# A change to a kernel

A Trainium2 kernel in Tile. Each change is traced through the code before it is run; then its result is given, and at the end why.

## The inputs

From the reference program:

~~~python
D_MODEL = 2048
BATCH = 1
SEQ = 512
DEPTH = 1
D_MIX = D_MODEL
D_CONV = D_MIX // 2
CONV_WIDTH = 3
N_HEADS = 8
HEAD_DIM = 128
D_ATTN = N_HEADS * HEAD_DIM
N_KV_HEADS = 2
GQA_GROUP = N_HEADS // N_KV_HEADS
D_KV = N_KV_HEADS * HEAD_DIM
N_BRANCH = 3
CMP_LEN = 32
CMP_STRIDE = 16
CMP_HIDDEN = 256
SLC_LEN = 64
N_SLC = 16
WINDOW = 512
Q_BLOCK = 128
ROPE_THETA = 10000.0
D_FF = 4 * D_MODEL
EPS = 1e-6
FORCE_BONUS = 1e4
D_IN = 3 * D_CONV + D_ATTN + 2 * N_BRANCH * D_KV + N_BRANCH * N_HEADS
kernel_name = "hybrid_shortconv_nsa_adaln_block"
_drawn_inputs = setup_inputs
def setup_inputs(seed: int = 0) -> dict:
    key = jax.random.key(seed)
    ks = jax.random.split(key, 24)
    f32 = jnp.float32
    def nrm(k, shape, s):
        return jax.random.normal(k, shape, f32) * s
    L = DEPTH
    return {
        "x": nrm(ks[0], (BATCH, SEQ, D_MODEL), 1.0),
        "c": nrm(ks[1], (BATCH, D_MODEL), 1.0),
        "w_ada": nrm(ks[2], (L, D_MODEL, 6 * D_MODEL), 0.5 * D_MODEL ** -0.5),
        "b_ada": nrm(ks[3], (L, 6 * D_MODEL), 0.02),
        "norm1_g": 1.0 + nrm(ks[4], (L, D_MODEL), 0.02),
        "w_in": nrm(ks[5], (L, D_MODEL, D_IN), D_MODEL ** -0.5),
        "conv_w": nrm(ks[6], (L, CONV_WIDTH, D_CONV), CONV_WIDTH ** -0.5),
        "conv_b": nrm(ks[7], (L, D_CONV), 0.02),
        "cmp_pe_k": nrm(ks[8], (L, CMP_LEN, HEAD_DIM), 0.1),
        "cmp_pe_v": nrm(ks[9], (L, CMP_LEN, HEAD_DIM), 0.1),
        "cmp_w1_k": nrm(ks[10], (L, CMP_LEN * HEAD_DIM, CMP_HIDDEN), (CMP_LEN * HEAD_DIM) ** -0.5),
        "cmp_w2_k": nrm(ks[11], (L, CMP_HIDDEN, HEAD_DIM), CMP_HIDDEN ** -0.5),
        "cmp_w1_v": nrm(ks[12], (L, CMP_LEN * HEAD_DIM, CMP_HIDDEN), (CMP_LEN * HEAD_DIM) ** -0.5),
        "cmp_w2_v": nrm(ks[13], (L, CMP_HIDDEN, HEAD_DIM), CMP_HIDDEN ** -0.5),
        "gnorm_conv_g": 1.0 + nrm(ks[14], (L, D_CONV), 0.02),
        "gnorm_attn_g": 1.0 + nrm(ks[15], (L, D_ATTN), 0.02),
        "w_out": nrm(ks[16], (L, D_MIX, D_MODEL), D_MIX ** -0.5),
        "norm2_g": 1.0 + nrm(ks[17], (L, D_MODEL), 0.02),
        "w_ff1": nrm(ks[18], (L, D_MODEL, D_FF), D_MODEL ** -0.5),
        "w_ff2": nrm(ks[19], (L, D_FF, D_MODEL), D_FF ** -0.5),
        "normf_g": 1.0 + nrm(ks[20], (D_MODEL,), 0.02),
    }
def setup_inputs(seed=0):
    import zlib
    import numpy as np
    out = dict(_drawn_inputs(seed))
    spreads = {}
    factors = {'norm1_g': 7.133,
     'conv_b': 191.53,
     'cmp_pe_k': 8.0,
     'cmp_pe_v': 13.234,
     'gnorm_conv_g': 112.316,
     'gnorm_attn_g': 109.901,
     'norm2_g': 18.091,
     'normf_g': 24.011}
    for name, (base, spread) in spreads.items():
        noise = np.random.default_rng([zlib.crc32(name.encode()), seed]).standard_normal(out[name].shape)
        drawn = base * np.exp(spread * noise) if base else spread * noise
        out[name] = __import__('jax').numpy.asarray(drawn.astype(out[name].dtype))
    for name, factor in factors.items():
        out[name] = (out[name] * factor).astype(out[name].dtype)
    return out
~~~

## The kernel

This version passes the check below. Parts that the changes do not touch are left out, as marked.

~~~python
import math
from contextlib import ExitStack
import concourse.bass as bass
import concourse.tile as tile
from concourse import mybir
from concourse._compat import with_exitstack
F32 = mybir.dt.float32
F32R = mybir.dt.float32r
BF16 = mybir.dt.bfloat16
AF = mybir.ActivationFunctionType
OP = mybir.AluOpType
AX = mybir.AxisListType
P = 128
T = 512
D = 2048
NK = D // P
HD = 128
NG = 2
NR = 4
NQ = T // P
NCMP = (T - 32) // 16 + 1
EPS = 1e-6
NEG = -1e30
SCALE = HD ** -0.5
BLOB = 1072
SLOT = 1032
NMAIN = 29
NSIDE = 7
# ... lines 29 to 32 left out
C_COS, C_SIN, C_ID, C_MASK, C_CMASK, C_ROW, C_END = 0, 512, 1024, 1152, 1280, 1408, 1409
M_SH1, M_SC1, M_G1, M_SH2, M_SC2, M_G2 = range(6)
class LazyWeights:
    def __init__(self, make, src, first):
        self.make, self.src, self.first, self.got = make, src, first, {}
    def __getitem__(self, i):
        if i not in self.got:
            self.got[i] = self.make(self.src[self.first + i])
        return self.got[i]
@with_exitstack
def hybrid_layer(ctx: ExitStack, tc: tile.TileContext, a, out):
    nc = tc.nc
    PSUM = bass.MemoryType.PSUM
    consts = ctx.enter_context(tc.tile_pool(name="consts", bufs=1))
    small = ctx.enter_context(tc.tile_pool(name="small", bufs=4))
    stage = ctx.enter_context(tc.tile_pool(name="stage", bufs=2))
    mainp = ctx.enter_context(tc.tile_pool(name="mainp", bufs=NMAIN))
    def slot(dtype=F32, name="m"):
        return mainp.tile([P, SLOT], dtype, name=name, tag="m")
    def pair(dtype=F32, name="m"):
        return slot(dtype, name)[:, :2 * T].rearrange("p (a b) -> p a b", a=2)
    def temp(shape=(P, T), dtype=F32, name="t"):
        return small.tile(list(shape), dtype, name=name, tag="t", bufs=5)
    def accum(name="sacc"):
        return small.tile([P, T], F32, name=name, tag="acc2k", bufs=2)
    def load(src, cols=1024):
        raw = stage.tile([P, BLOB], F32, name="raw", bufs=3)
        nc.sync.dma_start(out=raw[:, :cols], in_=src)
        return raw
    def weights(src, cols=1024, spare=False):
        raw = load(src, cols)
        if spare:
            wh, wl = slot(F32R, name="swh"), slot(F32R, name="swl")
        else:
            wh = stage.tile([P, BLOB], F32R, name="wh")
            wl = stage.tile([P, BLOB], F32R, name="wl")
        nc.scalar.activation(wh[:, :cols], raw[:, :cols], AF.Copy)
        nc.vector.tensor_tensor(out=wl[:, :cols], in0=raw[:, :cols], in1=wh[:, :cols].bitcast(F32),
                                op=OP.subtract)
        return wh, wl
    def split(dst, src):
        nc.scalar.activation(dst[:, 0], src, AF.Copy)
        nc.vector.tensor_tensor(out=dst[:, 1], in0=src, in1=dst[:, 0].bitcast(F32), op=OP.subtract)
    def mm3(ps, lh, ll, rh, rl, start, stop):
        nc.tensor.matmul(ps, lh, rh, start=start, stop=False)
        nc.tensor.matmul(ps, lh, rl, start=False, stop=False)
        nc.tensor.matmul(ps, ll, rh, start=False, stop=stop)
    cs = [pair(name="cs") for _ in range(2)]
    for i in range(2):
        src = a["c"][:, i * 1024:(i + 1) * 1024]
        nc.sync.dma_start(out=cs[i].rearrange("p a b -> p (a b)"),
                          in_=bass.AP(tensor=src.tensor, offset=src.offset, ap=[[0, P], [1, 1024]]))
    vec = consts.tile([P, V_END], F32, name="vec")
    nc.sync.dma_start(out=vec, in_=a["vec"][:, :V_END])
    xs = []
    for i in range(NK // 2):
        x2 = pair(name="x2")
        nc.sync.dma_start(out=x2, in_=a["xt"][i])
        xs.append(x2)
    cst = consts.tile([P, C_END - C_ID], F32, name="cst")
    nc.sync.dma_start(out=cst, in_=a["cst"][:, C_ID:])
    ident = cst[:, :P]
    cmask = cst[:, C_CMASK - C_ID:C_ROW - C_ID].rearrange("p (b n) -> p b n", b=NQ)
    rowv = cst[:, C_ROW - C_ID:]
    ident_r = consts.tile([P, P], F32R, name="ident_r")
    mask_r = consts.tile([P, P], F32R, name="mask_r")
    rot = pair(name="rot")
    cos, sin = rot[:, 0], rot[:, 1]
    ones = consts.tile([P, P], F32, name="ones")
    nc.vector.memset(ones, 1.0)
    eps = consts.tile([P, 1], F32, name="eps")
    nc.vector.memset(eps, EPS)
    mod = consts.tile([P, 96], F32, name="mod")
    aff = consts.tile([P, 2 * NK], F32, name="aff")
# ... lines 107 to 111 left out
    nc.scalar.activation(small.tile([P, 1], F32, name="junk"), eps, AF.Sqrt)
    def ada(n, early=False):
        acc = small.tile([P, 2], F32, name="acc")
# ... lines 115 to 124 left out
        nc.vector.scalar_tensor_tensor(out=mod[:, n:n + 1], in0=acc[:, 0:1], scalar=acc[:, 1:2],
                                       in1=vec[:, V_BADA + n:V_BADA + n + 1], op0=OP.add, op1=OP.add)
    def col(which, k):
        return mod[:, which * NK + k:which * NK + k + 1]
    def row_norm(bank, square, width, dst, t0=0, t1=NQ):
        total = bank()
        for t in range(t0, t1):
            nc.tensor.matmul(total[:, t:t + 1], square[:, t * P:(t + 1) * P], ones[:, 0:1],
                             start=True, stop=True)
        row_bcast(bank, total[:, t0:t1], width, dst[:, t0 * P:t1 * P])
    def row_bcast(bank, total, width, dst):
        n = total.shape[-1]
        rs = small.tile([P, NQ], F32, name="rs")[:, :n]
        nc.scalar.activation(rs, total, AF.Sqrt, scale=1.0 / width, bias=eps)
        nc.vector.reciprocal(rs, rs)
        dg = temp([P, NQ, P], name="dg")[:, :n]
        nc.vector.tensor_tensor(out=dg, in0=ident[:, None, :].to_broadcast([P, n, P]),
                                in1=rs[:, :, None].to_broadcast([P, n, P]), op=OP.mult)
        ps = bank()
        nc.tensor.matmul(ps[:, :n * P], ones, dg.rearrange("p a b -> p (a b)"), start=True, stop=True)
        nc.scalar.activation(dst, ps[:, :n * P], AF.Copy)
    def modulated(dst, x, k, which, sh):
        t = temp(name="tmod")[:, :x.shape[-1]]
        nc.scalar.activation(t, x, AF.Identity, scale=aff[:, which * NK + k:which * NK + k + 1],
                             bias=col(sh, k))
        split(dst, t)
    def scale_col(which, k, sc, g):
        nc.vector.scalar_tensor_tensor(out=aff[:, which * NK + k:which * NK + k + 1], in0=col(sc, k),
                                       scalar=1.0, in1=vec[:, g + k:g + k + 1], op0=OP.add, op1=OP.mult)
    proj = ExitStack()
    side = proj.enter_context(tc.tile_pool(name="side", bufs=NSIDE, reuse_waits="tile"))
    psp = proj.enter_context(tc.tile_pool(name="psp", bufs=8, space=PSUM))
    def bank():
        return psp.tile([P, T], F32, name="ps")
# ... lines 159 to 167 left out
    row_norm(bank, sx[:, 0], D, rb)
    def outer(ps, k, src, first, last, per=8, cut=0):
        wh, wl = weights(src)
        for n in range(per):
            s = slice((cut * per + n) * P, (cut * per + n + 1) * P)
            mm3(ps[n], wh[:, s], wl[:, s], hs[k][:, 0], hs[k][:, 1], first, last)
# ... lines 174 to 176 left out
    todo += [M_G1 * NK + k for k in range(NK)] + [w * NK + k for k in range(NK) for w in (M_SC2, M_SH2)] \
        + [M_G2 * NK + k for k in range(NK)]
    def more_ada(n, early=True):
        for _ in range(min(n, len(todo))):
            ada(todo.pop(0), early)
    for half in range(2):
        for grp in range(2):
            ps = [bank() for _ in range(8)]
            for k in range(8 * half, 8 * half + 8):
                if grp == 0:
# ... lines 187 to 194 left out
                    h = side.tile([P, 2, T], F32R, name="h") if k < NSIDE else pair(F32R, name="h_m")
# ... lines 196 to 200 left out
            for n in range(8):
                if half == 0:
                    if n % 2 == 0:
                        pp = pair(name="part")
                    part[grp, n] = pp[:, n % 2]
                    nc.scalar.activation(part[grp, n], ps[n], AF.Copy)
                else:
                    nc.vector.tensor_tensor(out=part[grp, n], in0=ps[n], in1=part[grp, n], op=OP.add)
        if half == 0:
            nc.scalar.activation(ident_r, ident, AF.Copy)
            nc.scalar.activation(mask_r, cst[:, C_MASK - C_ID:C_CMASK - C_ID], AF.Copy)
            nc.sync.dma_start(out=rot, in_=a["cst"][:, C_COS:C_ID].rearrange("p (a b) -> p a b", a=2))
    def rope(dst, ps):
        t = pair(name="rt")
        nc.vector.tensor_tensor(out=t[:, 0], in0=ps, in1=cos, op=OP.mult)
        nc.vector.tensor_tensor(out=t[0:64, 1], in0=ps[64:128], in1=sin[64:128], op=OP.mult)
        nc.vector.tensor_tensor(out=t[64:128, 1], in0=ps[0:64], in1=sin[0:64], op=OP.mult)
        nc.vector.tensor_tensor(out=dst, in0=t[:, 0], in1=t[:, 1], op=OP.add)
    def rope_split(dst, ps, scale):
        t = temp(name="rs2")
        rope(t, ps)
        nc.scalar.activation(dst[:, 0], t, AF.Copy, scale=scale)
        nc.vector.scalar_tensor_tensor(out=dst[:, 1], in0=t, scalar=scale, in1=dst[:, 0].bitcast(F32),
                                       op0=OP.mult, op1=OP.subtract)
    kc = pair(name="kc")
    vc = [part[0, 2], part[0, 3]]
    for g in range(NG):
        rope(kc[:, g], part[0, g])
    kwin = [pair(F32R, name="kwin") for _ in range(NG)]
    kslc = [consts.tile([P, 2, 32 + T], F32R, name=f"kslc{g}") for g in range(NG)]
    for g in range(NG):
        rope_split(kslc[g][:, :, 32:], part[0, 4 + g], 1.0)
        rope_split(kwin[g], part[0, 6 + g], 1.0)
    background = []
    def tick():
        if background:
            try:
                next(background[0])
            except StopIteration:
                background.pop(0)
    def project(src, tiles):
        ps = bank()
        for half in range(2):
            wh, wl = weights(src(half))
            for j in range(8):
                k = half * 8 + j
                s = slice(j * P, (j + 1) * P)
                mm3(ps, wh[:, s], wl[:, s], tiles[k][:, 0], tiles[k][:, 1], k == 0, k == NK - 1)
            tick()
            more_ada(1)
        return ps
    vcmp = consts.tile([P, NG, 2, P], F32R, name="vcmp")
    cw2 = pair(name="cw2").rearrange("p a b -> p (a b)")[:, :576]
    nc.sync.dma_start(out=cw2, in_=a["vec"][:, V_END:])
    def compress(which, src):
        pe = cw2[:, which * 32:which * 32 + 32]
        w2 = [cw2[:, 64 + (which * 2 + i) * P:64 + (which * 2 + i + 1) * P] for i in range(2)]
        parts = []
        for hf in range(2):
# ... lines 260 to 275 left out
        pc = bank()
# ... lines 277 to 291 left out
        nc.scalar.activation(tt, tt, AF.Tanh, scale=math.sqrt(2.0 / math.pi))
# ... lines 293 to 318 left out
    sacc = None
    for j in range(8):
# ... lines 321 to 323 left out
        got = []
# ... lines 325 to 337 left out
        nc.scalar.activation(z, v, AF.Identity, scale=cw[2], bias=vec[:, V_CB + j:V_CB + j + 1])
# ... lines 339 to 345 left out
        else:
            sq = temp(name="sq")
            nc.scalar.activation(sq, y, AF.Square)
            nc.vector.tensor_tensor(out=sacc, in0=sacc, in1=sq, op=OP.add)
    while background:
        tick()
    rc = accum("rc")
    row_norm(bank, sacc, 1024, rc)
    gates = consts.tile([P, NQ, NG, NR, 3], F32, name="gates")
    vv = {}
    for g in range(NG):
        pv = [bank() for _ in range(NQ)]
        for blk in range(4):
            wh, wl = weights(a["w_v"][g * 4 + blk], BLOB)
# ... lines 360 to 379 left out
    def head(n):
        q = pair(F32R, name="q")
        rope_split(q, raws[n], SCALE)
        qs.append(q)
    def mixed(j):
        y = ys[j // 2][:, j % 2]
        nc.vector.scalar_tensor_tensor(out=y, in0=y, scalar=vec[:, V_GC + j:V_GC + j + 1], in1=rc,
                                       op0=OP.mult, op1=OP.mult)
        m = pair(F32R, name="mix")
        split(m, y)
        mix.append(m)
    def between():
        for n in range(NR):
            head(n)
            yield
        for j in range(8):
            mixed(j)
            if j % 2:
                yield
# ... lines 399 to 422 left out
    pa = att.enter_context(tc.tile_pool(name="pa", bufs=8, reuse_waits="tile"))
    psw = att.enter_context(tc.tile_pool(name="psw", bufs=2, space=PSUM, reuse_waits="tile"))
    pss = att.enter_context(tc.tile_pool(name="pss", bufs=3, space=PSUM, reuse_waits="tile"))
    pst = att.enter_context(tc.tile_pool(name="pst", bufs=2, space=PSUM, reuse_waits="tile"))
    psv = att.enter_context(tc.tile_pool(name="psv", bufs=1, space=PSUM, reuse_waits="tile"))
    ssq = consts.tile([P, NG, NQ], F32, name="ssq")
    x1 = []
    def out_conv(m):
        if m % 2 == 0:
            x1.append(pair(name="x1"))
            out_conv.x = load(a["xt"][m // 2].rearrange("p a b -> p (a b)"))
        ps = psw.tile([P, T], F32, name="pw")
        wh, wl = weights(a["w_oc"][m])
        for k in range(8):
            s = slice(k * P, (k + 1) * P)
            mm3(ps, wh[:, s], wl[:, s], mix[k][:, 0], mix[k][:, 1], k == 0, k == 7)
        nc.vector.scalar_tensor_tensor(out=x1[m // 2][:, m % 2], in0=ps, scalar=col(M_G1, m),
                                       in1=out_conv.x[:, (m % 2) * T:(m % 2 + 1) * T],
                                       op0=OP.mult, op1=OP.add)
    def attention(g, qb):
        L = (qb + 1) * P
        qc = slice(qb * P, (qb + 1) * P)
        probs = {}
        pcx = small.tile([P, NR + 3, 32], F32, name="pc", bufs=2)
        nc.vector.memset(pcx[:, NR:], 0.0)
        pc = pcx[:, :NR]
        cm = cmask[:, qb]
        for b in (1, 2):
            kt = kslc[g] if b == 1 else kwin[g]
# ... lines 452 to 454 left out
            nm = small.tile([P, NR], F32, name="nm")
            sm = small.tile([P, NR], F32, name="sm")
            cf = small.tile([P, NR], F32, name="cf")
            for r in range(NR):
                q = qs[g * NR + r]
                s = pss.tile([P, T], F32, name="s")
# ... lines 461 to 466 left out
                p = pa.tile([P, T], F32, name="p")
# ... lines 468 to 477 left out
        if L == T:
            s = pss.tile([P, T], F32, name="s")
# ... lines 480 to 485 left out
        nm = small.tile([P, NR], F32, name="nm")
        sm = small.tile([P, NR], F32, name="sm")
        cf = small.tile([P, NR], F32, name="cf")
# ... lines 489 to 499 left out
        pv = psv.tile([P, T], F32, name="pv")
        for b in (1, 2):
            for kb in range(qb + 1):
                pt = pst.tile([P, T], F32, name="pt")
                for r in range(NR):
                    nc.tensor.transpose(pt[:, r * P:(r + 1) * P], probs[b, r][:, kb * P:(kb + 1) * P], ident)
                tt = pa.tile([P, 2, T], F32R, name="tt", bufs=3)
# ... lines 507 to 509 left out
            if b == 1:
                pt = pst.tile([P, T], F32, name="pt")
# ... lines 512 to 514 left out
                tt = pa.tile([P, 2, T], F32R, name="tt", bufs=3)
                split(tt, pt)
                mm3(pv, vcmp[:, g, 0], vcmp[:, g, 1], tt[:, 0], tt[:, 1], False, False)
        sq = temp(name="sq")
        nc.scalar.activation(sq, pv, AF.Square)
        for r in range(NR):
            nc.scalar.activation(ya[g * NR + r][:, qc], pv[:, r * P:(r + 1) * P], AF.Copy)
        sr = small.tile([P, P], F32, name="sr", bufs=1)
        nc.vector.tensor_reduce(out=sr, in_=sq.rearrange("p (r t) -> p t r", r=NR), axis=AX.X, op=OP.add)
        st = pst.tile([P, T], F32, name="pt")
        nc.tensor.matmul(st[:, 0:1], sr, ones[:, 0:1], start=True, stop=True)
        nc.vector.tensor_copy(ssq[:, g, qb:qb + 1], st[:, 0:1])
    for m in range(2):
        out_conv(m)
# ... lines 529 to 542 left out
    tot = small.tile([P, NQ], F32, name="tot")
    nc.vector.tensor_tensor(out=tot, in0=ssq[:, 0], in1=ssq[:, 1], op=OP.add)
    ra = accum("rc")
    row_bcast(lambda: pst.tile([P, T], F32, name="pt"), tot, 1024, ra)
    mixa = []
    for j in range(8):
# ... lines 549 to 554 left out
        if j % 4 == 0:
            out_conv(m)
            m += 1
    att.close()
    ffn = ExitStack()
    sidef = ffn.enter_context(tc.tile_pool(name="sidef", bufs=NSIDE, reuse_waits="tile"))
    psf = ffn.enter_context(tc.tile_pool(name="psf", bufs=8, space=PSUM, reuse_waits="tile"))
    def bankf():
        return psf.tile([P, T], F32, name="pf")
    halves = (slice(0, T // 2), slice(T // 2, T))
    whole = slice(0, T)
    def residual(ps, m, gate, c, sacc):
        xm = x1[m // 2][:, m % 2, c]
        nc.vector.scalar_tensor_tensor(out=xm, in0=ps[:, c], scalar=col(gate, m), in1=xm,
                                       op0=OP.mult, op1=OP.add)
        if sacc is None:
            return
        if m == 0:
            nc.scalar.activation(sacc[:, c], xm, AF.Square)
        else:
            sq = temp(name="sq")[:, c]
            nc.scalar.activation(sq, xm, AF.Square)
            nc.vector.tensor_tensor(out=sacc[:, c], in0=sacc[:, c], in1=sq, op=OP.add)
    def product(ps, w, rhs, c):
        for k in range(len(rhs)):
            wh, wl = w[k // 8]
            s = slice(k % 8 * P, (k % 8 + 1) * P)
            mm3(ps[:, c], wh[:, s], wl[:, s], rhs[k][:, 0, c], rhs[k][:, 1, c], k == 0, k == len(rhs) - 1)
    def kept(src, sides):
        raw = load(src)
        w = []
        for i in range(2):
            if sides:
                sides -= 1
                w.append(sidef.tile([P, 2, T], F32R, name="g").rearrange("p a b -> p (a b)"))
            else:
                w.append(slot(F32R, name="kw"))
        nc.scalar.activation(w[0][:, :1024], raw[:, :1024], AF.Copy)
        nc.vector.tensor_tensor(out=w[1][:, :1024], in0=raw[:, :1024], in1=w[0][:, :1024].bitcast(F32),
                                op=OP.subtract)
        return w
    sacc = accum()
    pm = [bankf() for _ in range(8)]
    for k in range(8):
        wh, wl = weights(a["w_oa"][k])
        for i in range(8):
            s = slice(i * P, (i + 1) * P)
            mm3(pm[i], wh[:, s], wl[:, s], mixa[k][:, 0], mixa[k][:, 1], k == 0, k == 7)
    for i in range(8):
        residual(pm[i], i, M_G1, whole, sacc)
    r2 = accum("rc")
    h2 = [pair(F32R, name="h2") for _ in range(NK)]
    def norm2(hf):
        c = halves[hf]
        row_norm(bankf, sacc, D, r2, 2 * hf, 2 * hf + 2)
        for k in range(NK):
            t = temp(name="xr")[:, :T // 2]
            nc.vector.tensor_tensor(out=t, in0=x1[k // 2][:, k % 2, c], in1=r2[:, c], op=OP.mult)
            modulated(h2[k][:, :, c], t, k, 1, M_SH2)
    ws = [[kept(a["w_oa2"][i], 2 if i < 3 else i == 3)] for i in range(8)]
    pm = [bankf() for _ in range(8)]
    for hf in range(2):
        for i in range(8):
            product(pm[i], ws[i], mixa, halves[hf])
            residual(pm[i], 8 + i, M_G1, halves[hf], sacc)
        norm2(hf)
    def relu2(ps, i):
        r = temp(name="relu")
        nc.scalar.activation(r, ps, AF.Relu)
        nc.vector.tensor_tensor(out=r, in0=r, in1=r, op=OP.mult)
        g = sidef.tile([P, 2, T], F32R, name="g") if i < NSIDE else pair(F32R, name="g_m")
        split(g, r)
        return g
    def emit(hf):
        c = halves[hf]
        for k in range(NK // 2):
            for m in (2 * k, 2 * k + 1):
                xm = x1[k][:, m % 2, c]
                nc.vector.scalar_tensor_tensor(out=xm, in0=xm, scalar=vec[:, V_NF + m:V_NF + m + 1],
                                               in1=rf[:, c], op0=OP.mult, op1=OP.mult)
            nc.sync.dma_start(out=out[hf, k], in_=x1[k][:, :, c])
    sacc = accum()
    rf = accum("rc")
    for fg in range(8):
        gs = []
        n = 0
        if fg == 0:
            n = 2
            ws = [[kept(a["w_f1"][2 * i + j], 2 * (j == 0)) for j in range(2)] for i in range(n)]
            pm = [bankf() for _ in range(n)]
            for i in range(n):
                product(pm[i], ws[i], h2, halves[0])
            for k in range(NK):
                for i in range(n):
                    wh, wl = ws[i][k // 8]
                    s = slice(k % 8 * P, (k % 8 + 1) * P)
                    c = halves[1]
                    mm3(pm[i][:, c], wh[:, s], wl[:, s], h2[k][:, 0, c], h2[k][:, 1, c], k == 0, k == NK - 1)
            for i in range(n):
                gs.append(relu2(pm[i], i))
        for i in range(n, 8):
            ps = bankf()
            product(ps, LazyWeights(weights, a["w_f1"], (fg * 8 + i) * 2), h2, whole)
            gs.append(relu2(ps, i))
        last = fg == 7
        for m in range(8 if last else NK):
            ps = bankf()
            product(ps, [weights(a["w_f2"][fg * NK + m])], gs, whole)
            residual(ps, m, M_G2, whole, sacc if last else None)
    ws = [[kept(a["w_f2"][7 * NK + m], 0)] for m in range(8, NK)]
    pm = [bankf() for _ in range(8)]
    for hf in range(2):
        for i in range(8):
            product(pm[i], ws[i], gs, halves[hf])
            residual(pm[i], 8 + i, M_G2, halves[hf], sacc)
        row_norm(bankf, sacc, D, rf, 2 * hf, 2 * hf + 2)
        emit(hf)
    ffn.close()
def _shape_constants(np):
    half = HD // 2
    inv = np.float32(10000.0) ** (-np.arange(0, HD, 2, dtype=np.float32) / np.float32(HD))
    ang = np.arange(T, dtype=np.float32)[None, :] * inv[:, None].astype(np.float32)
    cos, sin = np.cos(ang).astype(np.float32), np.sin(ang).astype(np.float32)
    cst = np.zeros((P, C_END), np.float32)
    cst[:half, C_COS:C_COS + T] = cst[half:, C_COS:C_COS + T] = cos
    cst[:half, C_SIN:C_SIN + T] = sin
    cst[half:, C_SIN:C_SIN + T] = -sin
    cst[:, C_ID:C_ID + P] = np.eye(P)
    i = np.arange(P)
    cst[:, C_MASK:C_MASK + P] = np.where(i[None, :] <= i[:, None], 0.0, NEG)
    n = np.arange(32)
    for b in range(NQ):
        ok = (16 * n[None, :] + 31 <= b * P + i[:, None]) & (n[None, :] < NCMP)
        cst[:, C_CMASK + b * 32:C_CMASK + (b + 1) * 32] = np.where(ok, 0.0, NEG)
    cst[:, C_ROW] = i >= 31
    return cst
def _layouts(np, x, c, w_ada, b_ada, norm1_g, w_in, conv_w, conv_b, cmp_pe_k, cmp_pe_v, cmp_w1_k,
             cmp_w2_k, cmp_w1_v, cmp_w2_v, gnorm_conv_g, gnorm_attn_g, w_out, norm2_g, w_ff1, w_ff2,
             normf_g):
    def tiles(w):
        k, n = w.shape
        h = k // 1024
        return w.reshape(h, 8, P, n // P, P).transpose(3, 0, 2, 1, 4).reshape(h * n // P, P, 1024)
    def cols(v):
        return v.reshape(-1, P).T
    w_in = w_in[0]
    d = {"cst": _shape_constants(np)}
    d["c"] = c
    d["xt"] = x[0].T.reshape(NK // 2, 2, P, T).transpose(0, 2, 1, 3)
    d["w_ada"] = w_ada[0].T.reshape(96, P, 2, 1024).transpose(0, 2, 1, 3).reshape(192, P, 1024)
    d["vec"] = np.concatenate(
        [cols(b_ada), cols(norm1_g), cols(conv_w), cols(conv_b), cols(gnorm_conv_g), cols(gnorm_attn_g),
# ... lines 707 to 717 left out
    d["cmp_w1"] = np.concatenate([w[0].reshape(8, 4, P, 256).transpose(0, 2, 1, 3).reshape(8, P, 1024)
                                  for w in (cmp_w1_k, cmp_w1_v)])
    d["w_oc"] = tiles(w_out[0][:1024])
    d["w_oa"] = w_out[0][1024:, :1024].reshape(8, P, 1024)
    d["w_oa2"] = tiles(w_out[0][1024:, 1024:])
    d["w_f1"] = tiles(w_ff1[0])
    d["w_f2"] = w_ff2[0].reshape(8, 8, P, NK, P).transpose(0, 3, 2, 1, 4).reshape(P, P, 1024)
    return d
OUT_SHAPE = (2, NK // 2, P, 2, T // 2)
def unpack(out):
    return out.transpose(0, 4, 1, 3, 2).reshape(1, T, D)
def kernel(**inputs):
    import numpy as np
# ... lines 731 to 735 left out
    args = {k[3:]: nc.dram_tensor(k, v.shape, mybir.dt.from_np(v.dtype), kind="ExternalInput").ap()
            for k, v in arrays.items()}
    out = nc.dram_tensor("out", OUT_SHAPE, F32, kind="ExternalOutput").ap()
# ... lines 739 to 743 left out
~~~

## The check

Each version is built for the chip and then run in the instruction-level simulator with its race detector on. The run must end, and the outputs must be finite and agree with the reference within bounds. A version can fail by a data race, a semaphore race, a deadlock, NaN or inf, wrong values, a read of memory that it has not written, or a refusal by the build. The simulator fills memory that was never written with NaN and refuses most reads of bytes that still belong to an earlier tile. Tile gives a tile its slot at its first write; tiles of one tag take their slots in the order in which the code first writes them, while other ready work may be reordered; a deadlock over slots is found when the kernel is built.

## Change 1, to the kernel above

~~~diff
--- before.py
+++ after.py
@@ -32,21 +32,17 @@
 V_BADA, V_N1, V_CW, V_CB, V_GC, V_GA, V_N2, V_NF, V_END = 0, 96, 112, 136, 144, 152, 160, 176, 192
 C_COS, C_SIN, C_ID, C_MASK, C_CMASK, C_ROW, C_END = 0, 512, 1024, 1152, 1280, 1408, 1409
 M_SH1, M_SC1, M_G1, M_SH2, M_SC2, M_G2 = range(6)
-class LazyWeights:
-    def __init__(self, make, src, first):
-        self.make, self.src, self.first, self.got = make, src, first, {}
-    def __getitem__(self, i):
-        if i not in self.got:
-            self.got[i] = self.make(self.src[self.first + i])
-        return self.got[i]
 @with_exitstack
 def hybrid_layer(ctx: ExitStack, tc: tile.TileContext, a, out):
     nc = tc.nc
     PSUM = bass.MemoryType.PSUM
     consts = ctx.enter_context(tc.tile_pool(name="consts", bufs=1))
     small = ctx.enter_context(tc.tile_pool(name="small", bufs=4))
-    stage = ctx.enter_context(tc.tile_pool(name="stage", bufs=2))
     mainp = ctx.enter_context(tc.tile_pool(name="mainp", bufs=NMAIN))
+    dram = ctx.enter_context(tc.tile_pool(name="dram", bufs=1, space=bass.MemoryType.DRAM))
+    front = ExitStack()
+    attc = front.enter_context(tc.tile_pool(name="attc", bufs=1))
+    stage = front.enter_context(tc.tile_pool(name="stage", bufs=2))
     def slot(dtype=F32, name="m"):
         return mainp.tile([P, SLOT], dtype, name=name, tag="m")
     def pair(dtype=F32, name="m"):
@@ -73,10 +69,10 @@
     def split(dst, src):
         nc.scalar.activation(dst[:, 0], src, AF.Copy)
         nc.vector.tensor_tensor(out=dst[:, 1], in0=src, in1=dst[:, 0].bitcast(F32), op=OP.subtract)
-    def mm3(ps, lh, ll, rh, rl, start, stop):
-        nc.tensor.matmul(ps, lh, rh, start=start, stop=False)
-        nc.tensor.matmul(ps, lh, rl, start=False, stop=False)
-        nc.tensor.matmul(ps, ll, rh, start=False, stop=stop)
+    def mm3(ps, lh, ll, rh, rl, start, stop, more=False):
+        nc.tensor.matmul(ps, lh, rh, start=start, stop=False, skip_group_check=more)
+        nc.tensor.matmul(ps, lh, rl, start=False, stop=False, skip_group_check=more)
+        nc.tensor.matmul(ps, ll, rh, start=False, stop=stop, skip_group_check=more)
     cs = [pair(name="cs") for _ in range(2)]
     for i in range(2):
         src = a["c"][:, i * 1024:(i + 1) * 1024]
@@ -89,13 +85,14 @@
         x2 = pair(name="x2")
         nc.sync.dma_start(out=x2, in_=a["xt"][i])
         xs.append(x2)
-    cst = consts.tile([P, C_END - C_ID], F32, name="cst")
-    nc.sync.dma_start(out=cst, in_=a["cst"][:, C_ID:])
-    ident = cst[:, :P]
-    cmask = cst[:, C_CMASK - C_ID:C_ROW - C_ID].rearrange("p (b n) -> p b n", b=NQ)
-    rowv = cst[:, C_ROW - C_ID:]
-    ident_r = consts.tile([P, P], F32R, name="ident_r")
-    mask_r = consts.tile([P, P], F32R, name="mask_r")
+    ident = consts.tile([P, P], F32, name="ident")
+    nc.sync.dma_start(out=ident, in_=a["cst"][:, C_ID:C_MASK])
+    cst = attc.tile([P, C_END - C_MASK], F32, name="cst")
+    nc.sync.dma_start(out=cst, in_=a["cst"][:, C_MASK:])
+    cmask = cst[:, C_CMASK - C_MASK:C_ROW - C_MASK].rearrange("p (b n) -> p b n", b=NQ)
+    rowv = cst[:, C_ROW - C_MASK:]
+    ident_r = attc.tile([P, P], F32R, name="ident_r")
+    mask_r = attc.tile([P, P], F32R, name="mask_r")
     rot = pair(name="rot")
     cos, sin = rot[:, 0], rot[:, 1]
     ones = consts.tile([P, P], F32, name="ones")
@@ -208,7 +205,7 @@
                     nc.vector.tensor_tensor(out=part[grp, n], in0=ps[n], in1=part[grp, n], op=OP.add)
         if half == 0:
             nc.scalar.activation(ident_r, ident, AF.Copy)
-            nc.scalar.activation(mask_r, cst[:, C_MASK - C_ID:C_CMASK - C_ID], AF.Copy)
+            nc.scalar.activation(mask_r, cst[:, :C_CMASK - C_MASK], AF.Copy)
             nc.sync.dma_start(out=rot, in_=a["cst"][:, C_COS:C_ID].rearrange("p (a b) -> p a b", a=2))
     def rope(dst, ps):
         t = pair(name="rt")
@@ -227,7 +224,7 @@
     for g in range(NG):
         rope(kc[:, g], part[0, g])
     kwin = [pair(F32R, name="kwin") for _ in range(NG)]
-    kslc = [consts.tile([P, 2, 32 + T], F32R, name=f"kslc{g}") for g in range(NG)]
+    kslc = [attc.tile([P, 2, 32 + T], F32R, name=f"kslc{g}") for g in range(NG)]
     for g in range(NG):
         rope_split(kslc[g][:, :, 32:], part[0, 4 + g], 1.0)
         rope_split(kwin[g], part[0, 6 + g], 1.0)
@@ -249,7 +246,7 @@
             tick()
             more_ada(1)
         return ps
-    vcmp = consts.tile([P, NG, 2, P], F32R, name="vcmp")
+    vcmp = attc.tile([P, NG, 2, P], F32R, name="vcmp")
     cw2 = pair(name="cw2").rearrange("p a b -> p (a b)")[:, :576]
     nc.sync.dma_start(out=cw2, in_=a["vec"][:, V_END:])
     def compress(which, src):
@@ -351,7 +348,7 @@
         tick()
     rc = accum("rc")
     row_norm(bank, sacc, 1024, rc)
-    gates = consts.tile([P, NQ, NG, NR, 3], F32, name="gates")
+    gates = attc.tile([P, NQ, NG, NR, 3], F32, name="gates")
     vv = {}
     for g in range(NG):
         pv = [bank() for _ in range(NQ)]
@@ -425,7 +422,7 @@
     pss = att.enter_context(tc.tile_pool(name="pss", bufs=3, space=PSUM, reuse_waits="tile"))
     pst = att.enter_context(tc.tile_pool(name="pst", bufs=2, space=PSUM, reuse_waits="tile"))
     psv = att.enter_context(tc.tile_pool(name="psv", bufs=1, space=PSUM, reuse_waits="tile"))
-    ssq = consts.tile([P, NG, NQ], F32, name="ssq")
+    ssq = attc.tile([P, NG, NQ], F32, name="ssq")
     x1 = []
     def out_conv(m):
         if m % 2 == 0:
@@ -443,7 +440,7 @@
         L = (qb + 1) * P
         qc = slice(qb * P, (qb + 1) * P)
         probs = {}
-        pcx = small.tile([P, NR + 3, 32], F32, name="pc", bufs=2)
+        pcx = attc.tile([P, NR + 3, 32], F32, name="pc", bufs=2)
         nc.vector.memset(pcx[:, NR:], 0.0)
         pc = pcx[:, :NR]
         cm = cmask[:, qb]
@@ -519,7 +516,7 @@
         nc.scalar.activation(sq, pv, AF.Square)
         for r in range(NR):
             nc.scalar.activation(ya[g * NR + r][:, qc], pv[:, r * P:(r + 1) * P], AF.Copy)
-        sr = small.tile([P, P], F32, name="sr", bufs=1)
+        sr = attc.tile([P, P], F32, name="sr")
         nc.vector.tensor_reduce(out=sr, in_=sq.rearrange("p (r t) -> p t r", r=NR), axis=AX.X, op=OP.add)
         st = pst.tile([P, T], F32, name="pt")
         nc.tensor.matmul(st[:, 0:1], sr, ones[:, 0:1], start=True, stop=True)
@@ -556,119 +553,306 @@
             out_conv(m)
             m += 1
     att.close()
+    front.close()
     ffn = ExitStack()
-    sidef = ffn.enter_context(tc.tile_pool(name="sidef", bufs=NSIDE, reuse_waits="tile"))
+    ffp = ffn.enter_context(tc.tile_pool(name="ffp", bufs=2, reuse_waits="tile"))
     psf = ffn.enter_context(tc.tile_pool(name="psf", bufs=8, space=PSUM, reuse_waits="tile"))
+    HT = T // 2
+    LO, HI = slice(0, HT), slice(HT, T)
+    halves = (LO, HI)
+    whole = slice(0, T)
     def bankf():
         return psf.tile([P, T], F32, name="pf")
-    halves = (slice(0, T // 2), slice(T // 2, T))
-    whole = slice(0, T)
-    def residual(ps, m, gate, c, sacc):
-        xm = x1[m // 2][:, m % 2, c]
-        nc.vector.scalar_tensor_tensor(out=xm, in0=ps[:, c], scalar=col(gate, m), in1=xm,
-                                       op0=OP.mult, op1=OP.add)
-        if sacc is None:
-            return
-        if m == 0:
+    def raw_blob(src):
+        raw = ffp.tile([P, 1024], F32, name="rw", bufs=6)
+        nc.sync.dma_start(out=raw, in_=src)
+        return raw
+    def hl_tile():
+        t = ffp.tile([P, 2, 1024], F32R, name="hl", bufs=3)
+        return t[:, 0], t[:, 1]
+    def hilo(dst, src):
+        nc.scalar.activation(dst[0], src, AF.Copy)
+        nc.vector.tensor_tensor(out=dst[1], in0=src, in1=dst[0].bitcast(F32), op=OP.subtract)
+        return dst
+    def square_into(sacc, xm, c, first):
+        if first:
             nc.scalar.activation(sacc[:, c], xm, AF.Square)
         else:
             sq = temp(name="sq")[:, c]
             nc.scalar.activation(sq, xm, AF.Square)
             nc.vector.tensor_tensor(out=sacc[:, c], in0=sacc[:, c], in1=sq, op=OP.add)
-    def product(ps, w, rhs, c):
-        for k in range(len(rhs)):
-            wh, wl = w[k // 8]
-            s = slice(k % 8 * P, (k % 8 + 1) * P)
-            mm3(ps[:, c], wh[:, s], wl[:, s], rhs[k][:, 0, c], rhs[k][:, 1, c], k == 0, k == len(rhs) - 1)
-    def kept(src, sides):
-        raw = load(src)
-        w = []
-        for i in range(2):
-            if sides:
-                sides -= 1
-                w.append(sidef.tile([P, 2, T], F32R, name="g").rearrange("p a b -> p (a b)"))
-            else:
-                w.append(slot(F32R, name="kw"))
-        nc.scalar.activation(w[0][:, :1024], raw[:, :1024], AF.Copy)
-        nc.vector.tensor_tensor(out=w[1][:, :1024], in0=raw[:, :1024], in1=w[0][:, :1024].bitcast(F32),
-                                op=OP.subtract)
-        return w
+    def residual(ps, m, c):
+        xm = x1[m // 2][:, m % 2, c]
+        nc.vector.scalar_tensor_tensor(out=xm, in0=ps[:, c], scalar=col(M_G1, m), in1=xm,
+                                       op0=OP.mult, op1=OP.add)
+        square_into(sacc, xm, c, m == 0)
+    x1d = [dram.tile([P, 2, T], F32, name=f"x1d{i}") for i in range(NK // 2)]
     sacc = accum()
     pm = [bankf() for _ in range(8)]
     for k in range(8):
-        wh, wl = weights(a["w_oa"][k])
+        wh, wl = hilo(hl_tile(), raw_blob(a["w_oa"][k]))
         for i in range(8):
             s = slice(i * P, (i + 1) * P)
             mm3(pm[i], wh[:, s], wl[:, s], mixa[k][:, 0], mixa[k][:, 1], k == 0, k == 7)
     for i in range(8):
-        residual(pm[i], i, M_G1, whole, sacc)
+        residual(pm[i], i, whole)
+        if i % 2:
+            nc.gpsimd.dma_start(out=x1d[i // 2], in_=x1[i // 2])
+    kept = []
+    for i in range(8):
+        if i < 3:
+            dst = hl_tile()
+        elif i == 3:
+            dst = [ffp.tile([P, 1024], F32R, name="sg", bufs=2) for _ in range(2)]
+        elif i == 4:
+            dst = [ffp.tile([P, 2, 2, HT], F32R, name="gt", bufs=3).rearrange("p a b c -> p (a b c)")
+                   for _ in range(2)]
+        else:
+            dst = [slot(F32R, name="kw")[:, :1024] for _ in range(2)]
+        kept.append(hilo(dst, raw_blob(a["w_oa2"][i])))
+    pm = [bankf() for _ in range(8)]
+    def late_out(hf):
+        c = halves[hf]
+        for i in range(8):
+            wh, wl = kept[i]
+            for k in range(8):
+                s = slice(k * P, (k + 1) * P)
+                mm3(pm[i][:, c], wh[:, s], wl[:, s], mixa[k][:, 0, c], mixa[k][:, 1, c], k == 0, k == 7)
+            residual(pm[i], 8 + i, c)
+            if i % 2:
+                j = 4 + i // 2
+                nc.gpsimd.dma_start(out=x1d[j][:, :, c], in_=x1[j][:, :, c])
+    B1, U6, T5, B2, T7, B3, T4 = range(7)
     r2 = accum("rc")
-    h2 = [pair(F32R, name="h2") for _ in range(NK)]
-    def norm2(hf):
+    tok = [[None] * 4 for _ in range(7)]
+    def tslot():
+        return slot(F32R, name="tk")[:, :4 * HT].rearrange("p (k h t) -> p k h t", k=2, h=2)
+    def tsplit(dst, src):
+        nc.scalar.activation(dst[:, :, 0], src, AF.Copy)
+        nc.vector.tensor_tensor(out=dst[:, :, 1], in0=src, in1=dst[:, :, 0].bitcast(F32), op=OP.subtract)
+    def sub(dst, x, y, op=OP.subtract):
+        nc.vector.tensor_tensor(out=dst, in0=x, in1=y, op=op)
+    def normed(kp, hf):
         c = halves[hf]
-        row_norm(bankf, sacc, D, r2, 2 * hf, 2 * hf + 2)
-        for k in range(NK):
-            t = temp(name="xr")[:, :T // 2]
-            nc.vector.tensor_tensor(out=t, in0=x1[k // 2][:, k % 2, c], in1=r2[:, c], op=OP.mult)
-            modulated(h2[k][:, :, c], t, k, 1, M_SH2)
-    ws = [[kept(a["w_oa2"][i], 2 if i < 3 else i == 3)] for i in range(8)]
-    pm = [bankf() for _ in range(8)]
-    for hf in range(2):
-        for i in range(8):
-            product(pm[i], ws[i], mixa, halves[hf])
-            residual(pm[i], 8 + i, M_G1, halves[hf], sacc)
-        norm2(hf)
-    def relu2(ps, i):
-        r = temp(name="relu")
-        nc.scalar.activation(r, ps, AF.Relu)
-        nc.vector.tensor_tensor(out=r, in0=r, in1=r, op=OP.mult)
-        g = sidef.tile([P, 2, T], F32R, name="g") if i < NSIDE else pair(F32R, name="g_m")
-        split(g, r)
-        return g
-    def emit(hf):
+        x = x1[kp]
+        t = temp((P, 2, HT), name="xr")
+        nc.vector.tensor_tensor(out=t, in0=x[:, :, c], in1=r2[:, None, c].to_broadcast([P, 2, HT]),
+                                op=OP.mult)
+        for u in range(2):
+            k = 2 * kp + u
+            nc.scalar.activation(x[:, u, c], t[:, u], AF.Identity, scale=aff[:, NK + k:NK + k + 1],
+                                 bias=col(M_SH2, k))
+    def low_tokens():
+        row_norm(bankf, sacc, D, r2, 0, 2)
+        for kp in range(8):
+            normed(kp, 0)
+            for u, i in ((0, B1), (1, B2)):
+                if kp % 2 == 0:
+                    tok[i][kp // 2] = tslot()
+                split(tok[i][kp // 2][:, kp % 2], x1[kp][:, u, LO])
+    def high_tokens(q):
+        xs2 = [x1[2 * q], x1[2 * q + 1]]
+        for j in range(2):
+            normed(2 * q + j, 1)
+        t5, t7 = temp((P, 2, HT), name="t5"), temp((P, 2, HT), name="t7")
+        for j, x in enumerate(xs2):
+            sub(t5[:, j], x[:, 0, LO], x[:, 0, HI])
+            sub(t7[:, j], x[:, 0, HI], x[:, 1, HI])
+        for i, t in ((T5, t5), (T7, t7)):
+            tok[i][q] = tslot()
+            tsplit(tok[i][q], t)
+        u6, t4 = temp((P, 2, HT), name="u6"), temp((P, 2, HT), name="t4")
+        tok[B3][q] = tslot()
+        for j, x in enumerate(xs2):
+            sub(u6[:, j], t5[:, j], x[:, 1, HI], OP.add)
+            sub(t4[:, j], x[:, 1, LO], u6[:, j])
+            split(tok[B3][q][:, j], x[:, 1, HI])
+        for i, t in ((U6, u6), (T4, t4)):
+            tok[i][q] = tslot()
+            tsplit(tok[i][q], t)
+    def operands(raw, only=None):
+        a11, a21, a22, a12 = raw
+        s1, s2 = [ffp.tile([P, 1024], F32, name="sg", bufs=2) for _ in range(2)]
+        sub(s1, a21, a22, OP.add)
+        sub(s2, s1, a11, OP.add)
+        skip = only is not None
+        if not skip:
+            yield hilo(hl_tile(), a11)
+        else:
+            yield None
+        yield hilo(hl_tile(), s2)
+        yield hilo(hl_tile(), s1)
+        if not skip:
+            yield hilo(hl_tile(), a12)
+        else:
+            yield None
+        sub(a21, a21, a11, OP.add)
+        yield hilo(hl_tile(), a21)
+        sub(s2, s2, a12, OP.add)
+        yield hilo(hl_tile(), s2)
+        yield hilo(hl_tile(), a22)
+    def run(ps, w, toks, first, last, base=0, n=8):
+        wh, wl = w
+        for k in range(n):
+            s = slice((base + k) * P, (base + k + 1) * P)
+            t = toks[k // 2][:, k % 2]
+            mm3(ps[:, :HT], wh[:, s], wl[:, s], t[:, 0], t[:, 1], first and k == 0, last and k == n - 1, True)
+    CHAIN = {B1: ("a", True, False), U6: ("b", True, False), T5: ("c", True, False),
+             B2: ("a", False, True), T7: ("b", False, False), B3: ("c", False, True),
+             T4: ("b", False, True)}
+    gd = [[[dram.tile([P, 2, 2, HT], F32R, name=f"g{f}_{i}_{j}") for j in range(2)] for i in range(7)]
+          for f in range(8)]
+    pre = {}
+    def snapshot(p):
+        p1 = ffp.tile([P, HT], F32, name="p1", bufs=3)
+        nc.scalar.activation(p1, pre[p][0][:, :HT], AF.Copy)
+        pre[p].append(p1)
+    def ahead(p, i):
+        w = hilo(hl_tile(), raw_blob(a["w_f1"][p, 0 if i == B1 else 3]))
+        if i == B1:
+            pre[p] = [bankf()]
+        run(pre[p][0], w, tok[i], i == B1, True)
+        if i == B1:
+            snapshot(p)
+    def ff1(p):
+        early = p in pre
+        raw = [raw_blob(a["w_f1"][p, b]) for b in range(4)]
+        ps = {}
+        ops = operands(raw, True if early else None)
+        x, y = temp((P, 2, HT), name="gx"), temp((P, 2, HT), name="gy")
+        for i, w in enumerate(ops):
+            ch, first, last = CHAIN[i]
+            if w is not None:
+                if first:
+                    ps[ch] = bankf()
+                    if ch == "a":
+                        pre[p] = [ps[ch]]
+                run(ps[ch], w, tok[i], first, True)
+                if i == B1:
+                    snapshot(p)
+            if i == B1:
+                ps["a"], p1 = pre[p]
+            b = ps[ch][:, :HT]
+            if i == U6:
+                sub(y[:, 1], p1, b)
+            elif i == T5:
+                sub(y[:, 0], b, p1, OP.add)
+            elif i == B2:
+                nc.scalar.activation(x[:, 0], b, AF.Relu)
+            elif i == T7:
+                sub(y[:, 0], b, y[:, 0])
+            elif i == B3:
+                sub(y[:, 1], b, y[:, 1], OP.add)
+                nc.scalar.activation(y, y, AF.Relu)
+                nc.scalar.activation(y, y, AF.Square)
+            elif i == T4:
+                sub(x[:, 1], b, p1)
+                nc.scalar.activation(x[:, 1], x[:, 1], AF.Relu)
+        nc.scalar.activation(x, x, AF.Square)
+        z, v = temp((P, 2, HT), name="gz"), temp((P, 2, HT), name="gv")
+        sub(z[:, 0], x[:, 0], y[:, 1])
+        sub(z[:, 1], y[:, 1], y[:, 0])
+        sub(v[:, 0], z[:, 0], y[:, 0], OP.add)
+        sub(v[:, 1], x[:, 1], v[:, 0])
+        for src, idx in ((x, (B1, B2)), (z, (T5, T7)), (v, (U6, T4))):
+            g = ffp.tile([P, 2, 2, HT], F32R, name="gt", bufs=3)
+            tsplit(g, src)
+            for j in range(2):
+                nc.gpsimd.dma_start(out=gd[p // 4][idx[j]][p % 4 // 2][:, p % 2], in_=g[:, j])
+        g = ffp.tile([P, 2, HT], F32R, name="gb", bufs=1)
+        split(g, y[:, 0])
+        nc.gpsimd.dma_start(out=gd[p // 4][B3][p % 4 // 2][:, p % 2], in_=g)
+    late_out(0)
+    low_tokens()
+    late_out(1)
+    ahead(0, B1)
+    row_norm(bankf, sacc, D, r2, 2, 4)
+    ahead(1, B1)
+    high_tokens(0)
+    ahead(2, B1)
+    high_tokens(1)
+    ahead(0, B2)
+    high_tokens(2)
+    ahead(1, B2)
+    ahead(2, B2)
+    high_tokens(3)
+    for p in range(32):
+        ff1(p)
+    ngate = consts.tile([P, NK], F32, name="ngate")
+    nc.vector.tensor_scalar(ngate, mod[:, M_G2 * NK:], -1.0, None, op0=OP.mult)
+    sacc = accum()
+    rf = accum("rc")
+    x1 = []
+    base = []
+    def update(m, c, src, neg=False):
+        xm = x1[m // 2][:, m % 2, c]
+        gate = ngate[:, m:m + 1] if neg else col(M_G2, m)
+        nc.vector.scalar_tensor_tensor(out=xm, in0=src, scalar=gate, in1=xm, op0=OP.mult, op1=OP.add)
+    def final(m, c):
+        square_into(sacc, x1[m // 2][:, m % 2, c], c, m == (c == HI))
+    for f in range(8):
+        for i in range(7):
+            for j in range(2):
+                tok[i][j] = tslot()
+                nc.gpsimd.dma_start(out=tok[i][j], in_=gd[f][i][j])
+            if f == 0 and i == 1:
+                for k in range(NK // 2):
+                    x1.append(pair(name="x1"))
+                    nc.gpsimd.dma_start(out=x1[k], in_=x1d[k])
+                for k in range(2):
+                    e = slot(name="base")
+                    base += [e[:, j * HT:(j + 1) * HT] for j in range(4)]
+        last = f == 7
+        for q in range(4):
+            raw = [raw_blob(a["w_f2"][4 * f + q, b]) for b in range(4)]
+            ps = [{}, {}]
+            for i, w in enumerate(operands(raw)):
+                ch, first, end = CHAIN[i]
+                for j in range(2):
+                    mp = 2 * q + j
+                    m = 2 * mp
+                    if first:
+                        ps[j][ch] = bankf()
+                    run(ps[j][ch], w, tok[i], first, True, 4 * j, 4)
+                    b = ps[j][ch][:, :HT]
+                    if i == B1:
+                        if f == 0:
+                            nc.scalar.activation(base[mp], b, AF.Copy)
+                        else:
+                            sub(base[mp], b, base[mp], OP.add)
+                        if last:
+                            update(m, HI, base[mp])
+                            update(m + 1, HI, base[mp], True)
+                            update(m + 1, LO, base[mp], True)
+                    elif i == U6:
+                        update(m, HI, b, True)
+                    elif i == T5:
+                        update(m + 1, HI, b, True)
+                    elif i == B2:
+                        update(m, LO, b)
+                        if last:
+                            final(m, LO)
+                    elif i == T7:
+                        update(m + 1, HI, b)
+                        if last:
+                            final(m + 1, HI)
+                    elif i == B3:
+                        update(m, HI, b)
+                        if last:
+                            final(m, HI)
+                    else:
+                        update(m + 1, LO, b)
+                        if last:
+                            final(m + 1, LO)
+    for hf in (1, 0):
         c = halves[hf]
+        row_norm(bankf, sacc, D, rf, 2 * hf, 2 * hf + 2)
         for k in range(NK // 2):
             for m in (2 * k, 2 * k + 1):
                 xm = x1[k][:, m % 2, c]
                 nc.vector.scalar_tensor_tensor(out=xm, in0=xm, scalar=vec[:, V_NF + m:V_NF + m + 1],
                                                in1=rf[:, c], op0=OP.mult, op1=OP.mult)
             nc.sync.dma_start(out=out[hf, k], in_=x1[k][:, :, c])
-    sacc = accum()
-    rf = accum("rc")
-    for fg in range(8):
-        gs = []
-        n = 0
-        if fg == 0:
-            n = 2
-            ws = [[kept(a["w_f1"][2 * i + j], 2 * (j == 0)) for j in range(2)] for i in range(n)]
-            pm = [bankf() for _ in range(n)]
-            for i in range(n):
-                product(pm[i], ws[i], h2, halves[0])
-            for k in range(NK):
-                for i in range(n):
-                    wh, wl = ws[i][k // 8]
-                    s = slice(k % 8 * P, (k % 8 + 1) * P)
-                    c = halves[1]
-                    mm3(pm[i][:, c], wh[:, s], wl[:, s], h2[k][:, 0, c], h2[k][:, 1, c], k == 0, k == NK - 1)
-            for i in range(n):
-                gs.append(relu2(pm[i], i))
-        for i in range(n, 8):
-            ps = bankf()
-            product(ps, LazyWeights(weights, a["w_f1"], (fg * 8 + i) * 2), h2, whole)
-            gs.append(relu2(ps, i))
-        last = fg == 7
-        for m in range(8 if last else NK):
-            ps = bankf()
-            product(ps, [weights(a["w_f2"][fg * NK + m])], gs, whole)
-            residual(ps, m, M_G2, whole, sacc if last else None)
-    ws = [[kept(a["w_f2"][7 * NK + m], 0)] for m in range(8, NK)]
-    pm = [bankf() for _ in range(8)]
-    for hf in range(2):
-        for i in range(8):
-            product(pm[i], ws[i], gs, halves[hf])
-            residual(pm[i], 8 + i, M_G2, halves[hf], sacc)
-        row_norm(bankf, sacc, D, rf, 2 * hf, 2 * hf + 2)
-        emit(hf)
     ffn.close()
 def _shape_constants(np):
     half = HD // 2
@@ -697,6 +881,9 @@
         return w.reshape(h, 8, P, n // P, P).transpose(3, 0, 2, 1, 4).reshape(h * n // P, P, 1024)
     def cols(v):
         return v.reshape(-1, P).T
+    def quads(w):
+        w = w.reshape(-1, 2, 2, P, 1024)
+        return np.stack([w[:, 0, 0], w[:, 1, 0], w[:, 1, 1], w[:, 0, 1]], axis=1)
     w_in = w_in[0]
     d = {"cst": _shape_constants(np)}
     d["c"] = c
@@ -720,8 +907,8 @@
     d["w_oc"] = tiles(w_out[0][:1024])
     d["w_oa"] = w_out[0][1024:, :1024].reshape(8, P, 1024)
     d["w_oa2"] = tiles(w_out[0][1024:, 1024:])
-    d["w_f1"] = tiles(w_ff1[0])
-    d["w_f2"] = w_ff2[0].reshape(8, 8, P, NK, P).transpose(0, 3, 2, 1, 4).reshape(P, P, 1024)
+    d["w_f1"] = quads(w_ff1[0].reshape(8, 2, P, 32, 2, P).transpose(3, 4, 1, 2, 0, 5))
+    d["w_f2"] = quads(w_ff2[0].reshape(8, 4, 2, P, 4, 2, 2, P).transpose(0, 4, 6, 2, 3, 5, 1, 7))
     return d
 OUT_SHAPE = (2, NK // 2, P, 2, T // 2)
 def unpack(out):
~~~

### Trace

1. Hunks in order.
   - `LazyWeights` is removed. A DRAM pool `dram` is added, and `stage` moves into an ExitStack `front` beside a new pool `attc`.
   - `mm3` gains `more`, which only feeds `skip_group_check`.
   - `cst` splits into `ident` (consts) and the rest (attc).
   - `kslc`, `vcmp`, `gates`, `ssq`, `pc`, `sr`, `ident_r` and `mask_r` move to `attc`.
   - After `att.close()` the feed-forward half is replaced. It has pool `ffp` (tags rw, hl, sg, gt, p1, gb), eight PSUM banks `pf`, seven token sets `tok`, DRAM spills `x1d` and `gd`, and seven-product matrix multiplies.
   - The layouts of `w_f1` and `w_f2` become `quads`.

2. Constants. `cst` now starts at `C_MASK`=1152 and is 257 wide. The mask is columns 0 to 128, `cmask` 128 to 256, `rowv` 256. `cst[:, :C_CMASK - C_MASK]` is 128 wide, equal to `mask_r`. `ident` loads 1024..1152. Every printed reader gets its old data.

3. Does anything use `stage` after `front.close()`? The new tail calls `raw_blob` and `hilo`, never `load` or `weights`. `att` closes first, then `front`, which is stack order. `dram` and `mainp` stay open.

4. Space per partition in the last phase, in bytes.
   - ffp: rw 24576, hl 24576, sg 8192, gt 12288, p1 3072, gb 2048, so 74752.
   - mainp: 29·4128 = 119712.
   - small: t 10240, acc2k 4096, and seven tiny printed tags of four buffers, 896 if each is rounded to 32 bytes.
   - consts: vec 768, ones 512, mod 384, aff 128, ident 512, ngate 64, eps 4 = 2372.
   - Sum: 212068 against about 208 KiB (about 212,800).
   - The old last phase held 58688 in stage plus sidef, and the net moved out of consts and small is 15460, so growth is 604. The margin is about 0.7 KB before tiles in the lines left out. The total cannot be closed exactly; the printed part fits.

5. Main slots: can low tokens deadlock? Held are x1 8, mixa 8 (taken as one pair each; the lines making them are left out) and kw 6 (i=5,6,7), so 22. `low_tokens` takes 8 more, 30 against 29. The last, `tok[B2][3]`, must wait. Its slot comes from `kept[5]`, read last in `late_out(1)` at i=5. Those matmuls need only `kept`, `mixa` and already owned `pm` banks, and they do not wait on the blocked split. They can be reordered ahead, so the wait ends.

6. PSUM in the same place: all eight `pm` banks are live when `row_norm(bankf, ...)` wants two. `pm[0]` frees after the matmuls and the `scalar_tensor_tensor` of `late_out(1)`, i=0. That instruction writes `xm` in HI and needs no temp; the square that needs one comes after it. So `total` and then `ps` get banks, r2 appears, and the temps move again. The cycle does not close.

7. Later slots. After `late_out(1)`: 8 x1 + 8 tok = 16. Each `high_tokens` adds 5 and frees 2: 19, 22, 25. For q=3, T5 and T7 give 27, B3 gives 28; x1[6] and x1[7] have had their last reads before U6 and T4 need slots, so the end is 28. In the f loop: 14 tok + 8 x1 + 2 base = 24. For f=1 five more fit and the rest wait on f=0 tokens, whose readers do not depend on f=1.

8. Other tags.
   - hl: three kept tiles are held until `late_out(1)`; the next hl is `ahead(0, B1)`, after it.
   - sg: the i=3 pair is likewise done before `operands` first writes s1.
   - p1 has 3: snapshots 0, 1, 2 come ahead, and the fourth comes in `ff1(3)`, after `ff1(0)` read the first.
   - t has 5: `high_tokens` writes xr, xr, t5, t7, u6, t4; the sixth takes the dead first xr. `ff1` holds y, x, z, v.
   - pf: q takes 6 of 8; next q's `a` pair fits and later banks wait on finished chains.

9. Algebra, first layer. `quads` orders a11, a21, a22, a12 with row = output parity v and column = input parity u, matching `w_f1`'s transpose. B11=x[0,LO], B12=x[0,HI], B21=x[1,LO], B22=x[1,HI]. T5=B11−B12, U6=T5+B22, T7=B12−B22, T4=B21−U6. The weights are s2=a11+a21+a22 for U6, s1 for T5, a11+a21 for T7, s2+a12 for B3, a22 for T4. This is the Winograd form with the second row negated. It requires C12=P1−M6+M5+M3, C22=M6+M7−M5−P1, C21=M6+M7+M4−P1. Do the additions in place of subtractions break it? `y[:,1]` is p1−M6, then plus (M5+M3); `y[:,0]` is M5+p1, then (M6+M7)−that; `x[:,1]` is (M6+M7+M4)−p1. All three match.

10. Second layer. x0=G11, x1=G21, y1=G12, y0=G22. z0=x0−y1=T5, z1=y1−y0=T7, v0=z0+y0=U6, v1=x1−v0=T4, and gb sends y0 to B3. The `w_f2` transpose gives [f,q,w,v,P,(j,k,P)], so `run(..., 4*j, 4)` picks output tile 4q+2j+w, equal to `m` and `m+1`. Updates: (m,HI) takes −M6, M5+M3 and base; (m+1,HI) takes −M5, M6+M7 and −base; (m+1,LO) takes M6+M7+M4 and −base; (m,LO) takes P1+P2. Base copies at f=0, adds through f=7, and is applied only there. It holds.

11. `final`: `m == (c == HI)` makes m=0 first for LO (at B2) and m=1 first for HI (at T7, before B3). Each `final` follows the last update of its half, so the sums start from written bytes.

12. PSUM bits: each chain starts with `start=True`, later runs have `start=False` and add. Reading between is allowed by the hardware when synchronised, as the Trainium skill's PSUM page says, and each chain owns its bank. No Vector instruction takes two PSUM tensors: p1 is an SBUF copy for that reason. The `has_written` state survives Scalar and Vector reads.

13. In-place normalisation: does it destroy the residual? `x1d` is written by DMA from x1 before `normed` overwrites it: pairs 0 to 3 whole, 4 to 7 per half. The overwrites are later accesses of the same tile, so Tile orders them. The reload is from `x1d`.

14. float32r DMAs: the skill's DMA page says a float32r destination always casts and needs the GpSimd queue. All `gd` writes and `tok` reads use `nc.gpsimd.dma_start`. `gd[f][i][j]` is [P,2,2,256], filled at `[:, p % 2]` by p%4//2=j, both halves before the read at f. All `gd` tiles have distinct names.

15. Weighing: algebra, slots and banks close. The riskiest access is the eighth low token plus `row_norm` banks around `late_out`; the operand-independent matmuls of `late_out(1)` close it. The residual risk is a build refusal over the thin space margin, with hidden small tiles unseen. The forecast is a pass.

Verdict before the run: it passes the check (chance of passing: 78 in 100).

### Result

The version passed the check. It also gave the right result on a Trainium2 chip.

## Why change 1 passed

A near version read memory that it had not written, or went out of bounds:

~~~text
RuntimeError: Attempt to read data for sbuf tensor sacc_15900 (id: 2098) accessed memory that's potentially conflicting with
  - sacc_6907 (line 53, id: 1261)
~~~

From that version to this one:

~~~diff
--- before.py
+++ after.py
@@ -790,5 +790,5 @@
         nc.vector.scalar_tensor_tensor(out=xm, in0=src, scalar=gate, in1=xm, op0=OP.mult, op1=OP.add)
     def final(m, c):
-        square_into(sacc, x1[m // 2][:, m % 2, c], c, m == 0)
+        square_into(sacc, x1[m // 2][:, m % 2, c], c, m == (c == HI))
     for f in range(8):
         for i in range(7):
~~~

The place where the near version broke is the start of the new `sacc` in the last trip, `f` = 7. The products run in the order `B1, U6, T5, B2, T7, B3, T4`. In `LO`, `final(m, LO)` at `B2` comes first, so m = 0 starts the sum. In `HI`, `final(m + 1, HI)` at `T7` comes before `final(m, HI)` at `B3`, so m = 1 starts it.

`square_into` writes `sacc[:, c]` outright only when `first` is true; otherwise it executes `in0=sacc[:, c]`. The line `m == (c == HI)` gives m == 1 for `HI` and m == 0 for `LO`, so the first access to each half is a write. The later `m = 0` call for `HI` then adds.

The near version has `m == 0`. There, `final(1, HI)` reads the `HI` half of the new `sacc` before anything has written it. The message says that a read of `sacc_15900` potentially conflicts with `sacc_6907`. That is an earlier accumulator of the two-slot tag `acc2k`, likely the previous `sacc` of the feed-forward part. Had that read returned, `final(0, HI)` would have overwritten the sum.

The rule comes from the check and the message: for most reads, a tile's bytes must be written under that tile before they are read. The two versions differ only in this line.

The trace in hindsight. Step 11 decided it: "m=1 first for HI (at T7, before B3)" is the ordering that the near version ignores. 

The recounts agree: 212068 bytes against about 212,800, 30 main slots wanted against 29 at the eighth low token, 28 after the last `high_tokens`, and 24 in the first trip over `f`.

Step 15 ranked the eighth low token as riskiest, while the near version failed at the accumulator that step 11 closed.

The result settles the thin space margin of step 4 and the slot and bank waits of steps 5 to 8 for the build. Steps 4 and 5 leaned on left-out lines, for the hidden small tiles and for one pair per `mixa` entry. The chip run agrees with the algebra of steps 9 and 10.

To carry over. When a rewrite changes the order in which output tiles finish, check for each half of an accumulator which index arrives first, and that the test choosing write over add names that index.
